# A change to a kernel

A Trainium2 kernel in Tile. Each change is traced through the code before it is run; then its result is given, and at the end why.

## The inputs

From the reference program:

~~~python
D_MODEL = 1024
BATCH = 1
SEQ = 512
DEPTH = 1
CTX_LEN = 256
GRID_W = 64
CHUNK = 128
RET_HEADS = 4
RET_DK = 256
RET_DV = 256
RET_W = RET_HEADS * RET_DK
ML_HEADS = 4
ML_DK = 256
ML_DV = 256
ML_W = ML_HEADS * ML_DK
CONV_W = 3
N_ML_GATES = 4 * ML_HEADS
N_GROUPS = 4
EXP_PER_GROUP = 8
N_EXPERTS = N_GROUPS * EXP_PER_GROUP
TOP_K = 2
D_EXPERT = 512
MOE_BLOCK = 128
DN_ALPHA = (2 * DEPTH) ** 0.25
DN_BETA = (8 * DEPTH) ** -0.25
ROPE_BASE = 10000.0
LN_EPS = 1e-5
NEG_INF = -1e30
IN_SIZES = [RET_W, RET_W, RET_W, RET_W, ML_W, ML_W, ML_W, ML_W, N_ML_GATES, D_MODEL, D_MODEL]
IN_COLS = int(sum(IN_SIZES))
IN_SPLITS = np.cumsum(IN_SIZES)[:-1].tolist()
kernel_name = "hybrid_retention_mlstm_hmoe_dit"
F32 = jnp.float32
_first_inputs = setup_inputs
_narrow_inputs = setup_inputs
~~~

The reference program's inputs, by name, type and shape:

~~~text
x: float32 [1, 512, 1024]
c: float32 [1, 1024]
ctx: float32 [1, 256, 1024]
c_ctx: float32 [1024]
w_ada: float32 [1, 1024, 6144]
b_ada: float32 [1, 6144]
w_in: float32 [1, 1024, 10256]
b_mgate: float32 [1, 16]
ml_conv_w: float32 [1, 3, 2048]
ml_conv_b: float32 [1, 2048]
ret_decay_logit: float32 [1, 2, 4]
w_ret_branch: float32 [1, 1024, 1024]
w_ml_branch: float32 [1, 1024, 1024]
w_out: float32 [1, 1024, 1024]
ln1_g: float32 [1, 1024]
ln1_b: float32 [1, 1024]
w_rg: float32 [1, 1024, 4]
b_rg: float32 [1, 4]
w_re: float32 [1, 1024, 32]
b_re: float32 [1, 32]
w_e1: float32 [1, 32, 1024, 512]
w_e3: float32 [1, 32, 1024, 512]
w_e2: float32 [1, 32, 512, 1024]
ln2_g: float32 [1, 1024]
ln2_b: float32 [1, 1024]
~~~

## The kernel

This version passes the check below. Parts that the changes do not touch are left out, as marked.

~~~python
from contextlib import ExitStack
import numpy as np
import concourse.bass as bass
import concourse.tile as tile
from concourse import mybir
from concourse.expressions import smin
F32 = mybir.dt.float32
F32R = mybir.dt.float32r
BF = mybir.dt.bfloat16
I32 = mybir.dt.int32
AF = mybir.ActivationFunctionType
OP = mybir.AluOpType
AX = mybir.AxisListType
PSUM = bass.MemoryType.PSUM
DRAM = bass.MemoryType.DRAM
P = 128
D = 1024
T = 512
TC = 256
NK = 8
# ... lines 21 to 27 stand in the diff
BIG = 1.0e30
COL = dict(rq=0, rk=1024, rv=2048, rg=3072, mq=4096, mk=5120, mv=6144, mo=7168, mg=8192, gr=8208, gm=9232)
def constants():
    f = np.float32
    p = np.arange(P)
    t = np.arange(T)
    freq = f(10000.0) ** (-np.arange(64, dtype=f) / f(64))
    pos = np.where((p < 64)[:, None], (t // 64)[None, :], (t % 64)[None, :]).astype(f)
    ang = (pos * freq[p % 64][:, None]).astype(f)
    trig = np.concatenate([np.cos(ang), np.sin(ang)], 1).astype(f)
    dist = ((np.arange(1408) - 256 - 384)[None, :] - p[:, None]).astype(f)
    dist = np.stack([np.maximum(dist[:, 256:], 0), np.minimum(dist[:, :1152], 0)])
    q = np.arange(P)
    no = f(-BIG)
    diag_f = np.where(q[None, :] >= p[:, None], f(0), no)
    diag_b = np.where(p[:, None] > q[None, :], f(0), no)
    zero = np.zeros((P, P), f)
    pen = np.concatenate([diag_f, zero, zero, diag_b], 1).astype(f)
    small = np.concatenate([
        np.eye(P, dtype=f),
        np.broadcast_to(np.arange(1, 65, dtype=f), (P, 64)),
        (p[:, None] < q[None, :]).astype(f),
        np.broadcast_to(np.arange(32, dtype=f) * 64, (P, 32)),
# ... lines 51 to 56 stand in the diff
    nc = tc.nc
    V, S, G, PE, SP = nc.vector, nc.scalar, nc.gpsimd, nc.tensor, nc.sync
    ES = ExitStack
    def dump(name, t):
        if dbg is not None and name in dbg:
# ... lines 62 to 64 left out
    root = ES()
    const = root.enter_context(tc.tile_pool(name="const", bufs=1))
    dram = root.enter_context(tc.tile_pool(name="dram", bufs=1, space=DRAM))
    tanh_d = [dram.tile([D, T], F32, name=f"tanh_d{g}") for g in range(2)]
    br_d = [dram.tile([D, T], F32, name=f"br_d{b}") for b in range(2)]
# ... lines 70 to 75 stand in the diff
    iota = small[:, 128:192]
    w_in = I["w_in"][0]
    def rsqrt(pool, var, shape, eps, scale=1.0, tag="rs", eng=None):
        e = eng or V
        v = pool.tile(shape, F32, tag=tag + "v", name="rs_v")
        e.tensor_scalar(v, var, eps, None, op0=OP.add)
        b = pool.tile(shape, I32, tag=tag + "b", name="rs_b")
        V.tensor_scalar(b, v.bitcast(I32), 1, None, op0=OP.logical_shift_right)
        y = pool.tile(shape, F32, tag=tag + "y", name="rs_y")
        V.tensor_scalar(y.bitcast(I32), b, -1, 0x5F3759DF, op0=OP.mult, op1=OP.add)
# ... lines 86 to 102 left out
        S.activation(e, e, AF.Exp, scale=-1.0)
        z = new("z")
        V.tensor_scalar(z, e, 2.0, None, op0=OP.add)
# ... lines 106 to 112 left out
        V.scalar_tensor_tensor(w, w, 1.0, z, op0=OP.add, op1=OP.mult)
        V.tensor_scalar(z, x, 0.0, None, op0=OP.min)
# ... lines 115 to 120 left out
    up = us.enter_context(tc.tile_pool(name="u", bufs=1, side="right"))
    u_lat = [up.tile([P, NK, T], F32R, name=f"u_lat{s}") for s in range(2)]
# ... lines 123 to 129 left out
    neg = [modp.tile([8, T], F32, name=f"neg{d}") for d in range(2)]
# ... lines 131 to 134 left out
    lop = stg.enter_context(tc.tile_pool(name="lo", bufs=2))
    pj = stg.enter_context(tc.tile_pool(name="pj", bufs=2, space=PSUM))
    pq = ES()
    pac = pq.enter_context(tc.tile_pool(name="pac", bufs=4, space=PSUM))
    mod_step = fill_step = iter(())
# ... lines 140 to 145 stand in the diff
            yield
    def piece_raw(src):
        raw = rawp.tile([P, NK, 256], F32, tag="raw", name="raw")
        SP.dma_start(raw, src.rearrange("(j p) f -> p j f", p=P))
        return raw
    def piece_parts(raw, rot=False):
        hi = hip.tile([P, NK, 256], F32R, tag="hi", name="w_hi")
        lo = lop.tile([P, NK, 256], F32R, tag="lo", name="w_lo")
        for a in range(2):
# ... lines 155 to 159 left out
            S.activation(h_, r_, AF.Copy)
# ... lines 161 to 168 left out
    ahead = ready.append
# ... lines 170 to 174 left out
        PE.matmul(ps, lh, rh, start=first, stop=False)
        PE.matmul(ps, lh, rl, start=False, stop=False)
        PE.matmul(ps, ll, rh, start=False, stop=last)
    def rot_cols(b):
        return lambda a: a[:, b * P:(b + 1) * P]
    def feat(ps, w, sel, u, ks=range(NK)):
        for k in ks:
            mm3(ps, (sel(w[0][:, k, :]), sel(w[1][:, k, :])), (u[0][:, k, :], u[1][:, k, :]), k == 0, k == NK - 1)
    def tok(ps, w, u, i):
# ... lines 184 to 189 left out
    sps = st.enter_context(tc.tile_pool(name="sps", bufs=1, space=PSUM))
# ... lines 191 to 194 left out
    SP.dma_start(crow[0:8, :], I["c"][0].rearrange("(j p) -> j p", p=P))
    SP.dma_start(crow[8:16, :], I["c_ctx"].rearrange("(j p) -> j p", p=P))
    xt = {}
    def row_load(i, src):
        t = sw.tile([P, 2, D], F32, tag="xt", name="xt")
        SP.dma_start(t, src.rearrange("(i p) d -> p i d", p=P))
        xt[i], xt[i + 1] = t[:, 0, :], t[:, 1, :]
    row_load(2, I["x"][0, 0:256])
    row_load(4, I["x"][0, 256:512])
    wada, brow, raws = {}, {}, []
    for n in (0, 2, 1, 3):
        wada[n] = sw.tile([P, NK, 512], F32, tag="wada", name="wada", bufs=3)
        SP.dma_start(wada[n], I["w_ada"][0, :, n * 512:(n + 1) * 512].rearrange("(j p) f -> p j f", p=P))
        brow[n] = sw.tile([1, 512], F32, tag="brow", name="brow", bufs=3)
        SP.dma_start(brow[n], I["b_ada"][0:1, n * 512:(n + 1) * 512])
        if n == 2:
            raws = [piece_raw(columns(a, 0)) for a in ("rq", "rk")]
    row_load(0, I["ctx"][0])
    lg0 = modp.tile([P, 8], F32, name="lg0")
    SP.dma_start(lg0, I["ret_decay_logit"][0].rearrange("(o a) b -> o (a b)", o=1).to_broadcast([P, 8]))
# ... lines 215 to 233 left out
    def row_turn(tiles):
        a, b = tiles[0], tiles[1] + 1
        for j in range(0, NK, 2):
            px = pj.tile([P, 2, 2, P], F32, tag="pj", name="px")
            for jj in range(2):
                for i in range(2):
                    PE.transpose(px[:, jj, i, :], xt[tiles[i]][:, (j + jj) * P:(j + jj + 1) * P], ident)
            S.activation(xn[:, j:j + 2, a * P:b * P], px.rearrange("p j i t -> p j (i t)"), AF.Copy)
    def modulation(n):
# ... lines 243 to 249 left out
        S.activation(part, pm, AF.Copy)
        pt = sps.tile([P, 512], F32, tag="pt", name="pt")
        for k in range(4):
            PE.transpose(pt[:, k * P:(k + 1) * P], part[:, k * P:(k + 1) * P], ident)
        V.tensor_reduce(mod[:, 4 * n:4 * n + 4, :], pt.rearrange("p (t g r) -> p t r g", t=4, g=4)[:, :, 0:2, :],
                        axis=AX.X, op=OP.add)
        if n >= 2:
            V.tensor_scalar(scp[:, 4 * n - 8:4 * n - 4, :], mod[:, 4 * n:4 * n + 4, :], 1.0, None, op0=OP.add)
    def modulated(v, js):
        dst, lo, hi = ((u_lat, 256, 768), (u_ctx, 0, 256))[v]
        rest = []
        for j in js:
            uu = sw.tile([P, hi - lo], F32, tag=f"uu{v}", name="uu")
            V.tensor_scalar(uu, xn[:, j, lo:hi], scp[:, j, v:v + 1], mod[:, j, v:v + 1], op0=OP.mult, op1=OP.add)
            S.activation(dst[0][:, j, :], uu, AF.Copy)
            rest.append(lambda j=j, uu=uu: V.tensor_sub(dst[1][:, j, :], uu, f32(dst[0][:, j, :])))
            if len(rest) > 1:
                rest.pop(0)()
        rest.pop()()
    first = [[pac.tile([P, T], F32, tag="acc", name="ps_q") for b in range(2)] for a in range(2)]
    EN = mybir.EngineType
    with tc.manual_schedule(engines={EN.PE, EN.DVE, EN.Activation}):
        pc = sps.tile([P, 512], F32, tag="pt", name="pc")[:, 0:16]
        PE.transpose(pc, crow, ident[0:16, 0:16])
        S.activation(csg, pc, AF.Tanh, scale=0.5)
        V.scalar_tensor_tensor(csg, csg, 1.0, pc, op0=OP.add, op1=OP.mult)
        V.tensor_scalar(cs, csg, 0.5, None, op0=OP.mult)
        for v in range(2):
            V.tensor_copy(cst.rearrange("p j (r v) -> p v j r", v=2)[:, v],
                          cs[:, 8 * v:8 * v + 8].rearrange("p (j o) -> p j o", o=1).to_broadcast([P, NK, 16]))
# ... lines 280 to 306 left out
    V.tensor_copy(lg, log_sigmoid(sp0, lg0, [P, 8], tag="lgs"))
# ... lines 308 to 453 left out
    def turn(branch, h, qh, hn, pool):
        pt = (pool or pj).tile([P, 2, 256], F32, tag="acc" if pool else "pj", name="ps_f")
# ... lines 456 to 462 left out
        ps = pst.tile([P, 256], F32, tag="ps_s", name="ps_s")
# ... lines 464 to 467 left out
    def mod_rows():
        mw = mrs.enter_context(tc.tile_pool(name="mw", bufs=2, side="right"))
        for n in range(4):
# ... lines 471 to 479 left out
            row = mw.tile([1, D], F32, tag="mrow", name="mrow_", bufs=1)
# ... lines 481 to 487 left out
    r2 = rt_s.enter_context(tc.tile_pool(name="r2", bufs=2, reuse_waits="tile"))
# ... lines 489 to 505 left out
    def rotate(dst, off, w, pss=()):
# ... lines 507 to 512 left out
        t1 = r2.tile([P, 2, T], F32, tag="rt1", name="rt1", bufs=1)
# ... lines 514 to 527 left out
        ps = pj.tile([P, 2, TC], F32, tag="pj", name="ps_k")
# ... lines 529 to 532 left out
    def ret_att(h, dec, gate):
# ... lines 534 to 536 left out
        def front(n):
            qh, kt = units[n]
# ... lines 539 to 551 left out
        for n, (qh, kt) in enumerate(units):
# ... lines 553 to 598 left out
        S.activation(y, ps, AF.Identity, bias=cw[:, f, 3:4], scale=cw[:, f, 1:2])
# ... lines 600 to 602 left out
        S.activation(t, y, AF.Tanh, scale=(1.0 if f < 8 else 16.0))
        V.scalar_tensor_tensor(y, t, 1.0, y, op0=OP.add, op1=OP.mult)
# ... lines 605 to 631 left out
    def ml_att(h, nm, gate):
# ... lines 633 to 645 left out
        def front(n):
            qh, kt = units[n]
            ps = scores(kt, qh)
            res = []
            for d in range(2):
# ... lines 651 to 655 left out
                col = aT[:, kt, 4 * d + h:4 * d + h + 1]
# ... lines 657 to 674 left out
        for n, (qh, kt) in enumerate(units):
# ... lines 676 to 680 left out
            if kt == 0:
                acc = [[pac.tile([P, 258], F32, tag="acc", name="acc") for s in range(2)] for d in range(2)]
            res = pend.pop(n)
            for d in range(2):
                if res[d] is None:
                    continue
                hl, lo, hi = res[d]
                for s in range(2):
# ... lines 689 to 691 left out
                    last = kt == 2 + 2 * qh + s if d == 0 else kt == 5
                    PE.matmul(acc[d][s], hl[0][:, sl], v[0][:, kt, :], start=(kt == 0), stop=False)
                    PE.matmul(acc[d][s], hl[0][:, sl], v[1][:, kt, :], start=False, stop=False)
                    PE.matmul(acc[d][s], hl[1][:, sl], v[0][:, kt, :], start=False, stop=last)
            if kt == 5:
                hs = []
                for s in range(2):
# ... lines 699 to 707 left out
                    S.activation(hh, acc[0][s][:, 0:256], AF.Copy, scale=rd[:, 0:1])
                    V.scalar_tensor_tensor(hh, acc[1][s][:, 0:256], rd[:, 1:2], hh, op0=OP.mult, op1=OP.add)
                    hs.append(hh)
                finish(1, h, qh, hs, gate, EPS, False)
    b2 = ES()
    def branch_in(pool, brw, b):
        raw = brw.tile([P, NK, T], F32, tag="brw", name="brw")
        for j in range(0, NK, 2):
            SP.dma_start(raw[:, j:j + 2, :], br_d[b][j * P:(j + 2) * P, :].rearrange("(j p) t -> p j t", p=P))
        hl = [pool.tile([P, NK, T], F32R, name=f"b{b}{s}") for s in range(2)]
# ... lines 718 to 720 left out
    for h in range(H):
# ... lines 722 to 724 left out
        def fill(h=h, gate=gate):
# ... lines 726 to 730 left out
            w = piece(I["w_ret_branch"][0, :, 0:256])
# ... lines 732 to 736 left out
            for c in range(2):
                yield
                tg = att.tile([P, T], F32, tag="tg", name="tg")
                SP.dma_start(tg, tanh_d[0][c * P:(c + 1) * P, :])
                ps = pj.tile([P, T], F32, tag="pj", name="ps_b")
# ... lines 742 to 744 left out
        nxt = ready.pop()
# ... lines 746 to 749 left out
    if dbg is not None and "br0" in dbg:
# ... lines 751 to 755 left out
    y1 += [y1p.tile([P, T], F32, name=f"y1{f}") for f in range(2, NK)]
    tgp = b1.enter_context(tc.tile_pool(name="tgp", bufs=2))
    mpool = b1.enter_context(tc.tile_pool(name="mpool", bufs=1))
    def branch(b, hl, wname):
        for n in range(0 if b else 1, 4):
            w = piece(I[wname][0, :, 256 * n:256 * n + 256])
            if b == 1:
                w_out(n)
            for c in range(2):
                f = 2 * n + c
                tg = tgp.tile([P, T], F32, tag="tg", name="tg")
                SP.dma_start(tg, tanh_d[b][f * P:(f + 1) * P, :])
                ps = pj.tile([P, T], F32, tag="pj", name="ps_b")
# ... lines 769 to 782 left out
    yp = rights.enter_context(tc.tile_pool(name="yp", bufs=1, side="right"))
    y, wo = [], []
    for g in range(2):
        y.append([yp.tile([P, NK, 256], F32R, name=f"y{g}{s}") for s in range(2)])
        wo.append([yp.tile([P, NK, 512], F32R, name=f"wo{g}{s}") for s in range(2)])
    wp = ES()
    g1p = wp.enter_context(tc.tile_pool(name="g1p", bufs=1, side="right"))
    def w_out(n):
        c = slice(256 * n, 256 * n + 256)
        raw = rawp.tile([P, NK, 256], F32, tag="raw", name="raw")
        SP.dma_start(raw, I["w_out"][0, :, c].rearrange("(j p) f -> p j f", p=P))
        g1 = g1p.tile([P, 256], F32, tag="g1", name="g1")
        SP.dma_start(g1, mod_d[0, c].rearrange("(o d) -> o d", o=1).to_broadcast([P, 256]))
        S.activation(g1, g1, AF.Copy, scale=0.5)
        G.tensor_mul(raw, raw, g1.rearrange("p (o f) -> p o f", o=1).to_broadcast([P, NK, 256]))
        for k_ in range(0, NK, 2):
            split(wo[n // 2], raw[:, k_:k_ + 2, :], lambda a: a[:, k_:k_ + 2, 256 * (n % 2):256 * (n % 2) + 256])
    branch(1, mhl, "w_ml_branch")
    b1.close()
    fp.close()
# ... lines 803 to 810 stand in the diff
        slots.extend((pool, f"w{len(slots) + i}") for i in range(n))
    pieces = [(e, m) for e in range(NE) for m in range(3)]
    W = {}
    loads = []
    def load(n):
# ... lines 816 to 818 left out
        pool, tag = slots[n % sum(RING)]
        if m < 2:
            t = pool.tile([P, NK, FE], F32, tag=tag, name=f"w{m}")
            src = I[("w_e1", "w_e3")[m]][0, e].rearrange("(p j) f -> p j f", j=NK)
        else:
            t = pool.tile([P, 4, D], F32, tag=tag, name="w2")
            src = I["w_e2"][0, e].rearrange("(j p) f -> p j f", p=P)
        loads.append(SP.dma_start(t, src))
        if n >= 10:
            tc.add_manual_dep(loads[n].ins, loads[n - 3].ins.name,
                              mybir.DependencyInfo(mybir.DependencyClass.Sync, mybir.DependencyReason.DATA),
                              reason="few loads under way, so that a store never queues behind many")
        W.setdefault(e, []).append(t)
    ring_slots(RING[0], "left", root)
    po = ES()
    gps = root.enter_context(tc.tile_pool(name="gps", bufs=1, space=PSUM))
# ... lines 835 to 840 stand in the diff
        SP.dma_start(t, src.rearrange("(o d) -> o d", o=1).to_broadcast([P, D]))
        return t
    l1g = rows(xp, "l1g", I["ln1_g"][0])
    l1b = rows(xp, "l1b", I["ln1_b"][0])
    xrs = [xp.tile([P, D], F32, name=f"xr{i}") for i in range(4)]
    wr = bc.tile([P, NK, 36], F32, name="wr")
    SP.dma_start(wr[:, :, 0:4], I["w_rg"][0].rearrange("(p j) e -> p j e", j=NK))
    SP.dma_start(wr[:, :, 4:36], I["w_re"][0].rearrange("(p j) e -> p j e", j=NK))
    rb = bc.tile([P, 36], F32, name="rb")
    SP.dma_start(rb[:, 0:4], I["b_rg"][0:1, :].to_broadcast([P, 4]))
    SP.dma_start(rb[:, 4:36], I["b_re"][0:1, :].to_broadcast([P, 32]))
    rc = bc.tile([P, 192], F32, name="rc")
    SP.dma_start(rc, I["small"][:, 192:384])
    down = rc[:, 160:192]
    big = bc.tile([P, 4], F32, name="big")
    V.memset(big, -BIG)
    tri = bc.tile([P, P], BF, name="tri")
    V.tensor_copy(tri, rc[:, 0:128])
# ... lines 859 to 873 stand in the diff
        r = bc.tile([P, D], F32, name=name)
        V.tensor_copy(r.rearrange("p (j q) -> p q j", j=NK), t.rearrange("p (q j) -> p q j", j=NK))
        return r
    sh2 = permuted("sh2", mod_d[1])
    sc2 = permuted("sc2", mod_d[2])
    V.tensor_scalar(sc2, sc2, 1.0, None, op0=OP.add)
    def rsqrt1(var, eps):
        v = p2.tile([P, 1], F32, tag="rnv", name="rs_v")
        V.tensor_scalar(v, var, eps, None, op0=OP.add)
        yield
        y = p2.tile([P, 1], F32, tag="rny", name="rs_y", bufs=4)
        V.tensor_scalar(y.bitcast(I32), v.bitcast(I32), -0.5, 0x5F3759DF, op0=OP.mult, op1=OP.add)
# ... lines 886 to 902 left out
        live = dict(enumerate(gens))
# ... lines 904 to 917 left out
    onesf = bc.tile([P, P], F32, name="onesf2")
    V.memset(onesf, 1.0)
    fr = bc.tile([P, 4, NK], F32, name="fr")
    for a, src in enumerate((I["ln1_g"][0], I["ln1_b"][0], mod_d[1], mod_d[2])):
        SP.dma_start(fr[:, a, :], src.rearrange("(p j) -> p j", j=NK))
    V.tensor_scalar(fr[:, 3, :], fr[:, 3, :], 1.0, None, op0=OP.add)
    def each(a, js):
        return fr[:, a, js].rearrange("p (j o) -> p j o", o=1).to_broadcast([P, 4, 36])
    pc = pr.tile([P, 144], F32, tag="ps_l", name="ps_c")
    for hf in range(2):
        js = slice(4 * hf, 4 * hf + 4)
        R = p2.tile([P, D], F32, tag="up", name="R")[:, 0:576].rearrange("p (j a e) -> p j a e", j=4, a=4)
        G.tensor_mul(R[:, :, 3, :], wr[:, js, :], each(2, js))
        G.tensor_mul(R[:, :, 2, :], wr[:, js, :], each(3, js))
        G.tensor_mul(R[:, :, 0, :], R[:, :, 2, :], each(1, js))
        G.tensor_mul(wr[:, js, :], R[:, :, 2, :], each(0, js))
# ... lines 934 to 937 left out
    C = bc.tile([P, 4, 36], F32, name="C")
    V.tensor_copy(C.rearrange("p a e -> p (a e)"), pc)
    V.tensor_add(C[:, 3, :], C[:, 3, :], rb)
    def over(a, t, n):
        return a.rearrange("p (t o) -> p t o", o=1).to_broadcast([P, t, n])
    def first_max(src, nt, n, tag):
        m = p2.tile([P, 2], F32, tag="m" + tag, name="m")[:, 0:nt]
        V.reduce_max(m, src, axis=AX.X)
        yield
        c = p2.tile([P, 2, n], F32, tag="c" + tag, name="c", bufs=1)[:, 0:nt]
        for t in range(nt):
            V.scalar_tensor_tensor(c[:, t, :], src[:, t, :], m[:, t:t + 1], down[:, 0:n], op0=OP.is_equal, op1=OP.mult)
        yield
        mx = p2.tile([P, 2], F32, tag="mx" + tag, name="mx")[:, 0:nt]
        V.reduce_max(mx, c, axis=AX.X)
        yield
        return m, c, mx
    def route(i, nt, lt):
        ts = slice(i, i + nt)
# ... lines 957 to 962 left out
        le = p2.tile([P, 2, NE], F32, tag="le", name="le", bufs=1)[:, 0:nt]
        V.tensor_add(le.rearrange("p t (g e) -> p t g e", g=4), lt[:, :, 4:36].rearrange("p t (g e) -> p t g e", g=4),
                     out_[:, 0:nt].rearrange("p t (g o) -> p t g o", o=1).to_broadcast([P, nt, 4, 8]))
        yield
        Ef = Ea[:, ts]
        m1, c, mx = yield from first_max(le, nt, NE, "1")
        V.tensor_tensor(Ef[:, :, 0, :], c, over(mx, nt, NE), op=OP.is_equal)
# ... lines 970 to 972 left out
        m2_, c, mx = yield from first_max(le, nt, NE, "2")
        V.tensor_tensor(Ef[:, :, 1, :], c, over(mx, nt, NE), op=OP.is_equal)
        yield
        V.tensor_add(Eb[:, ts, :], Ef[:, :, 0, :], Ef[:, :, 1, :])
        ps = pr.tile([P, 2, NE], F32, tag="ps_r", name="ps_r")[:, 0:nt]
# ... lines 978 to 982 left out
        def ranked():
            V.scalar_tensor_tensor(rm[:, ts, :], ps, 1.0, Eb[:, ts, :], op0=OP.add, op1=OP.mult)
            rr = p2.tile([P, 2, 2, NE], F32, tag="rr", name="rr", bufs=1)[:, 0:nt]
            yield
            V.tensor_mul(rr, Ef, ps.rearrange("p t (o e) -> p t o e", o=1).to_broadcast([P, nt, 2, NE]))
            yield
            V.tensor_reduce(rank[:, ts, :], rr, axis=AX.X, op=OP.add)
        def weights():
# ... lines 991 to 998 left out
            V.reduce_sum(sm, ex, axis=AX.X)
# ... lines 1000 to 1004 left out
            V.tensor_scalar(wk[:, ts, 0], sm, 1.0 / ALPHA, None, op0=OP.mult)
            yield
            V.tensor_mul(wk[:, ts, 1], wk[:, ts, 0], ed)
        return counted, ranked, weights
    for i in range(4):
        SP.dma_start(xrs[i], I["x"][0, i * P:(i + 1) * P, :])
    for n in range(RING[0]):
        load(n)
    def affine(z, st, dst, gain, bias, by=lambda a: a):
        mv, rs = st
        V.scalar_tensor_tensor(by(dst), z, mv[:, 0:1], by(gain), op0=OP.subtract, op1=OP.mult)
        V.scalar_tensor_tensor(dst, dst, rs, bias, op0=OP.mult, op1=OP.add)
    def affine_a(z, st, dst, gain, bias, by=lambda a: a, eng=G):
        mv, rs = st
        nb = p2.tile([P, 1], F32, tag="nb", name="nb")
        V.scalar_tensor_tensor(nb, mv[:, 0:1], -1.0, rs, op0=OP.mult, op1=OP.mult)
# ... lines 1021 to 1037 stand in the diff
            pso[i, c] = gps.tile([P, 512], F32, tag=f"g{2 * i % 4 + c}", name="ps_o")
        for kt in ks:
            mm3(pso[i, c], [a[:, kt, i % 2 * P:i % 2 * P + P] for a in y[i // 2]], [a[:, kt, :] for a in wo[c]],
                kt == 0, kt == NK - 1)
    def residual(i, c):
# ... lines 1043 to 1045 left out
        z = xrs[i]
# ... lines 1047 to 1050 left out
    def turn(i):
        zj = xrs[i].rearrange("p (q j) -> p j q", j=NK)
        for b in range(2):
            ps = pr.tile([P, 512], F32, tag="ps_t", name="ps_t", bufs=2)
            for j in range(4):
                PE.transpose(ps[:, j * P:(j + 1) * P], zj[:, 4 * b + j, :], ident)
            ZT[i, b] = ps
    def row_logits(i, b):
        zT = p2.tile([P, 4, P], F32, tag="zT", name="zT", bufs=1)
        S.activation(zT, ZT[i, b], AF.Copy)
# ... lines 1061 to 1064 left out
    def norm1(i):
        affine(xrs[i], ONE[i], xrs[i], l1g, l1b)
        BN[i] = bn_of(xrs[i], "2")
    def norm1_steps(i):
        mv, rs = ONE[i]
        z = xrs[i]
        V.scalar_tensor_tensor(z, z, mv[:, 0:1], l1g, op0=OP.subtract, op1=OP.mult)
        yield
        V.scalar_tensor_tensor(z, z, rs, l1b, op0=OP.mult, op1=OP.add)
        yield
        BN[i] = bn_of(z, "2")
    def keep(i):
        S.dma_start(x1_d[i * P:(i + 1) * P, :], xrs[i])
# ... lines 1078 to 1088 left out
    def new_up(i):
        UP[i] = p2.tile([P, D], F32, tag="up", name="up")
    def norm2(i, fn, js=slice(0, NK), **kw):
        c = slice(js.start * P, js.stop * P)
        fn(xrs[i].rearrange("p (q j) -> p q j", j=NK)[:, :, js], TWO[i], UP[i][:, c], sc2[:, c], sh2[:, c],
           lambda a: a.rearrange("p (j q) -> p q j", q=P), **kw)
# ... lines 1095 to 1109 stand in the diff
        def last_half(i):
            yield from residual(i, 1)
            yield from first_norm(i)
        def second(i):
            TWO[i] = yield from aggregate(BN[i])
# ... lines 1115 to 1128 left out
        keep(0)
# ... lines 1130 to 1137 left out
        part_1(0, G)
# ... lines 1139 to 1142 left out
        keep(1)
        part_2(0, G)
# ... lines 1145 to 1159 left out
        part_1(1, G)
# ... lines 1161 to 1163 left out
        keep(2)
        cnt0()
        part_2(1, G)
# ... lines 1167 to 1174 left out
        run(residual(3, 1))
        turn(3)
        row_logits(3, 0)
        row_logits(3, 1)
        run(first_norm(3), second(2), logits(2, lt2[:, 0, :]), wts0())
# ... lines 1180 to 1188 stand in the diff
            yield from second(3)
            yield from logits_a(3)
            yield
            yield from logits_b(3, lt3[:, 0, :])
        (cnt2, rank2, wts2), *_ = run(route(2, 1, lt2), last_norm())
# ... lines 1194 to 1205 stand in the diff
        cnt3()
# ... lines 1207 to 1215 stand in the diff
    for b in range(4):
        PE.matmul(cp, ones, Eb[:, b, :], start=(b == 0), stop=(b == 3))
    cnt = moec.tile([P, NE], I32, name="cnt")
    V.tensor_copy(cnt, cp)
    nblk = moec.tile([P, NE], I32, name="nblk")
    V.tensor_scalar(nblk, cnt, 31, None, op0=OP.add)
    V.tensor_scalar(nblk, nblk, 5, None, op0=OP.logical_shift_right)
    wp.close()
    rights.close()
    ring_slots(RING[1], "right", root)
    po.close()
    mo = ES()
    ring_slots(RING[2], "left", mo)
    mr = mo.enter_context(tc.tile_pool(name="mr", bufs=2, side="right", reuse_waits="tile"))
    mb = mo.enter_context(tc.tile_pool(name="mb", bufs=2, reuse_waits="tile"))
    m1p = mo.enter_context(tc.tile_pool(name="m1p", bufs=1, reuse_waits="tile"))
    hps = mo.enter_context(tc.tile_pool(name="hps", bufs=2, space=PSUM))
# ... lines 1233 to 1257 stand in the diff
            tc.declare_no_dep(o.ins, q_.ins, reason="each slot has its own rows")
# ... lines 1259 to 1266 stand in the diff
        return t
    def turned(h):
        pt = tps.tile([P, 512], F32, tag="tp", name="ps_ht")[:, 0:P].rearrange("p (c s) -> p c s", c=2)
        for c in range(2):
            PE.transpose(pt[:, c, :], h[:, c * P:(c + 1) * P], ident[0:64, 0:64])
# ... lines 1272 to 1282 stand in the diff
    def output_q(h, w2, yq):
        hT = turned(h)
        py = yps.tile([P, 512], F32, tag="py", name="ps_y")
        for kt in range(4):
            for a in range(4):
# ... lines 1288 to 1342 stand in the diff
        nil = m1p.tile([P, NE], F32, tag="nil", name="nil")
# ... lines 1344 to 1351 stand in the diff
        for a, src in enumerate((eoff, obase)):
            V.tensor_mul(rr, E8, src.rearrange("p (o e) -> p o e", o=1).to_broadcast([P, 8, NE]))
            V.reduce_sum(sel[:, a, :], rr, axis=AX.X)
        r8 = rank.rearrange("p i k -> p (i k)")
        V.scalar_tensor_tensor(sel[:, 1, :], sel[:, 1, :], -64.0, sel[:, 0, :], op0=OP.add, op1=OP.subtract)
        V.tensor_scalar(sel[:, 2, :], r8, 63.5, None, op0=OP.is_gt)
# ... lines 1358 to 1363 stand in the diff
            n = nb
# ... lines 1365 to 1388 stand in the diff
    def slot(n, name):
        pool, tag = slots[n % sum(RING)]
        return pool.tile([P, 4, D], F32, tag=tag, name=name)
    x1 = slot(96, "x1")
    SP.dma_start(x1, x1_d.rearrange("(i p) d -> p i d", p=P))
    l2 = slot(97, "l2")
    for a, name in enumerate(("ln2_g", "ln2_b")):
        SP.dma_start(l2[:, a, :], I[name][0:1, :].to_broadcast([P, D]))
    ys = [slot(98 + k, "ys") for k in range(2)]
    p2 = mb
    dg = l2[:, 2, :].rearrange("p (a q) -> p a q", q=P)
    for i in range(4):
        for k in range(2):
            V.tensor_scalar(dg[:, 2 * i + k, :], ident, wk[:, i, k:k + 1], None, op0=OP.mult)
    for i in range(4):
        for k in range(2):
            G.indirect_dma_start(out=ys[k][:, i, :], out_offset=None, in_=y_d,
                                 in_offset=bass.IndirectOffsetOnAxis(ap=yrow[:, i, k:k + 1], axis=0),
                                 bounds_check=64 * NE + 1535, oob_is_err=False)
    zs = []
    for i in range(4):
        banks = ((gps, "g0"), (gps, "g1")), ((gps, "g2"), (gps, "g3")), ((hps, "ph"), (hps, "ph")), ((yps, "py"), (tps, "tp"))
        zs.append([pool.tile([P, 512], F32, tag=tag, name="ps_z") for pool, tag in banks[i]])
        for c, ps in enumerate(zs[i]):
            PE.matmul(ps, ident, x1[:, i, 512 * c:512 * c + 512], start=True, stop=False)
    def total(i):
# ... lines 1415 to 1417 left out
        if i == 0:
            for c, ps in enumerate(zs[i]):
                h = slice(512 * c, 512 * c + 512)
                V.scalar_tensor_tensor(x1[:, i, h], ys[1][:, i, h], wk[:, i, 1:2], ps, op0=OP.mult, op1=OP.add)
            zs[i] = [x1[:, i, 0:512], x1[:, i, 512:1024]]
        bn = p2.tile([P, 2, 6], F32, tag="bn", name="bn")
        for c, ps in enumerate(zs[i]):
# ... lines 1425 to 1427 left out
        if i == 3:
            for c, ps in enumerate(zs[i]):
                h = slice(512 * c, 512 * c + 512)
                V.scalar_tensor_tensor(x1[:, i, h], ps, mv[:, 0:1], l2[:, 0, h], op0=OP.subtract, op1=OP.mult)
            for c in range(2):
                h = slice(512 * c, 512 * c + 512)
                V.scalar_tensor_tensor(x1[:, i, h], x1[:, i, h], rs, l2[:, 1, h], op0=OP.mult, op1=OP.add)
                SP.dma_start(out[i * P:(i + 1) * P, h], x1[:, i, h])
# ... lines 1436 to 1438 left out
        for c, ps in enumerate(zs[i]):
            S.activation(x1[:, i, 512 * c:512 * c + 512], ps, AF.Identity, bias=nb, scale=rs)
    def finish_row(i):
        for c in range(2):
            h = slice(512 * c, 512 * c + 512)
            z = x1[:, i, h]
            V.tensor_mul(z, z, l2[:, 0, h])
            yield
            G.tensor_add(z, z, l2[:, 1, h])
# ... lines 1448 to 1454 left out
    root.close()
# ... lines 1456 to 1458 left out
def kernel(**inputs):
# ... lines 1460 to 1463 left out
    for name, a in [(n, inputs[n]) for n in _INS] + list(constants().items()):
        a = np.ascontiguousarray(a)
        arrays[f"in_{name}_dram"] = a
        aps[name] = nc.dram_tensor(f"in_{name}_dram", a.shape, mybir.dt.from_np(a.dtype), kind="ExternalInput").ap()
    out = nc.dram_tensor("out_0_dram", (T, D), F32, kind="ExternalOutput").ap()
# ... lines 1469 to 1471 left out
    return np.asarray(r.results[0]["out_0_dram"]).reshape(1, T, D)
~~~

## The check

Each version is built for the chip and then run in the instruction-level simulator with its race detector on. The run must end, and the outputs must be finite and agree with the reference within bounds. A version can fail by a data race, a semaphore race, a deadlock, NaN or inf, wrong values, a read of memory that it has not written, or a refusal by the build. The simulator fills memory that was never written with NaN and refuses most reads of bytes that still belong to an earlier tile. Tile gives a tile its slot at its first write; tiles of one tag take their slots in the order in which the code first writes them, while other ready work may be reordered; a deadlock over slots is found when the kernel is built.

## Change 1, to the kernel above

~~~diff
--- before.py
+++ after.py
@@ -21,7 +21,8 @@
 H = 4
 NE = 32
 FE = 512
-RING = (2, 6, 2)
+RING = (2, 6, 3)
+NC = 112
 YB = 2
 ALPHA = 2.0 ** 0.25
 EPS = 1e-5
@@ -51,6 +52,8 @@
         np.broadcast_to(np.arange(32, 0, -1, dtype=f), (P, 32)),
         (p[:, None] <= q[None, :]).astype(f),
         (p[:, None] >= q[None, :]).astype(f),
+        (4 * (128 * np.arange(4)[None, :] + p[:, None])).astype(f),
+        (p[:, None] // 32).astype(f),
     ], 1).astype(f)
     return {"trig": trig, "dist": dist, "pen": pen, "small": np.ascontiguousarray(small)}
 def build(tc, I, out, dbg=None):
@@ -70,6 +73,8 @@
     mod_d = dram.tile([4, D], F32, name="mod_d")
     x1_d = dram.tile([T, D], F32, name="x1_d")
     y_d = dram.tile([NE * 64 + 1536, D], F32, name="y_d")
+    u_d = dram.tile([4 * T, 256], F32, name="u_d")
+    inv_d = dram.tile([32 * NC, 1], I32, name="inv_d")
     small = const.tile([P, 192], F32, name="small")
     SP.dma_start(small, I["small"][:, 0:192])
     ident = small[:, 0:128]
@@ -140,6 +145,7 @@
     def y_fill():
         plain = modp.tile([P, P], F32, name="plain")
         V.tensor_scalar(plain, aT[:, 0, 0:1].to_broadcast([P, P]), 0.0, 0.0, op0=OP.min, op1=OP.max)
+        SP.dma_start(inv_d.rearrange("(s c) o -> s (c o)", c=NC), plain[0:32, 0:NC].bitcast(I32))
         for a in range(28):
             SP.dma_start(y_d[P * a:P * a + P, :].rearrange("p (a f) -> p a f", f=P),
                          plain.rearrange("p (o f) -> p o f", o=1).to_broadcast([P, NK, P]))
@@ -803,8 +809,6 @@
     stg.close()
     pa.close()
     moec = root.enter_context(tc.tile_pool(name="moec", bufs=1))
-    u2p = root.enter_context(tc.tile_pool(name="u2p", bufs=1))
-    u2 = [u2p.tile([P, 4, D], BF, name=f"u2{s}") for s in range(3)]
     slots = []
     def ring_slots(n, side, stack):
         pool = stack.enter_context(tc.tile_pool(name=f"ring{len(slots)}", bufs=1, side=side, reuse_waits="tile"))
@@ -835,6 +839,7 @@
     pr = po.enter_context(tc.tile_pool(name="pr", bufs=1, space=PSUM))
     xp = po.enter_context(tc.tile_pool(name="xp", bufs=1))
     bc = po.enter_context(tc.tile_pool(name="bc", bufs=1))
+    u2 = [bc.tile([P, 4, D], BF, name=f"u2{s}") for s in range(3)]
     p2 = po.enter_context(tc.tile_pool(name="p2", bufs=2))
     def rows(pool, name, src):
         t = pool.tile([P, D], F32, name=name)
@@ -859,15 +864,19 @@
     ones = bc.tile([P, P], BF, name="ones")
     V.memset(ones, 1.0)
     Eb = bc.tile([P, 4, NE], BF, name="Eb")
-    rm = moec.tile([P, 4, NE], F32, name="rm")
+    rm = bc.tile([P, 4, NE], F32, name="rm")
     wk = moec.tile([P, 4, 2], F32, name="wk")
     rank = moec.tile([P, 4, 2], F32, name="rank")
     yrow = moec.tile([P, 4, 2], I32, name="yrow")
     Ea = moec.tile([P, 4, 2, NE], F32, name="Ea")
     obase = moec.tile([P, NE], F32, name="obase")
-    orow = moec.tile([P, NE], I32, name="orow")
+    ocol = moec.tile([P, NE], I32, name="ocol")
     eoff = moec.tile([P, NE], F32, name="eoff")
     SP.dma_start(eoff, I["small"][:, 320:352])
+    own = moec.tile([P, 5], F32, name="own")
+    SP.dma_start(own, I["small"][:, 640:645])
+    owni = moec.tile([P, 5], I32, name="owni")
+    V.tensor_copy(owni, own)
     def permuted(name, src):
         t = p2.tile([P, D], F32, tag="up", name="rw")
         SP.dma_start(t, src.rearrange("(o d) -> o d", o=1).to_broadcast([P, D]))
@@ -1021,17 +1030,14 @@
         S.activation(by(dst), z, AF.Identity, bias=nb, scale=rs)
         G.tensor_mul(dst, dst, gain)
         eng.tensor_add(dst, dst, bias)
-    def xg_banks(GN, n):
-        ts = [gps.tile([P, NK // n, GN, 64], F32, tag=f"g{a}", name="xg") for a in range(n)]
-        return ts
     def one_hot(sg, i, e, GN):
         V.tensor_tensor(sg, iota[:, 0:64].rearrange("p (o s) -> p o s", o=1).to_broadcast([P, GN, 64]),
                         rm[:, i, e:e + GN].rearrange("p (e o) -> p e o", o=1).to_broadcast([P, GN, 64]), op=OP.is_equal)
     def gather_of(xg, sg, i):
         for j in range(NK):
             for s_ in range(3):
-                PE.matmul(xg[j // 4][:, j % 4], u2[s_][:, i, j * P:(j + 1) * P], sg,
-                          start=(i == 0 and s_ == 0 and j % 4 == 0), stop=(i == 3 and s_ == 2 and j % 4 == 3))
+                PE.matmul(xg[j // 2][:, j % 2], u2[s_][:, i, j * P:(j + 1) * P], sg,
+                          start=(i == 0 and s_ == 0 and j % 2 == 0), stop=(i == 3 and s_ == 2 and j % 2 == 1))
     BN, ONE, TWO, LT, UP, LP, ZT, pso = {}, {}, {}, {}, {}, {}, {}, {}
     def product(i, c, ks):
         if ks[0] == 0:
@@ -1095,15 +1101,16 @@
     def part_1(i, eng, js=slice(0, NK)):
         c = slice(js.start * P, js.stop * P)
         S.activation(u2[0][:, i, c], UP[i][:, c], AF.Copy)
-        eng.tensor_sub(UP[i][:, c], UP[i][:, c], u2[0][:, i, c])
+        S.dma_start(u_d[4 * P * i:4 * P * i + 4 * P, :].rearrange("(p a) f -> p (a f)", a=4)[:, c], UP[i][:, c])
+        eng.tensor_sub(xrs[i][:, c], UP[i][:, c], u2[0][:, i, c])
     def part_2(i, eng, js=slice(0, NK)):
         c = slice(js.start * P, js.stop * P)
-        S.activation(u2[1][:, i, c], UP[i][:, c], AF.Copy)
-        eng.tensor_sub(u2[2][:, i, c], UP[i][:, c], u2[1][:, i, c])
+        S.activation(u2[1][:, i, c], xrs[i][:, c], AF.Copy)
+        eng.tensor_sub(u2[2][:, i, c], xrs[i][:, c], u2[1][:, i, c])
     lt01 = p2.tile([P, 2, 36], F32, tag="lt", name="lt")
     lt2 = p2.tile([P, 1, 36], F32, tag="lt1", name="lt1")
     lt3 = p2.tile([P, 1, 36], F32, tag="lt1", name="lt1")
-    sg0 = bc.tile([P, 4, 2, 64], BF, name="sg0")
+    sg0 = bc.tile([P, 4, 4, 64], BF, name="sg0")
     with tc.manual_schedule(engines={EN.PE, EN.DVE, EN.Activation, EN.Pool}):
         def first_norm(i):
             ONE[i] = yield from aggregate(BN[i])
@@ -1180,9 +1187,9 @@
         new_up(2)
         norm2(2, affine_a)
         part_1(2, G)
-        xg = xg_banks(2, 2)
+        xg = [gps.tile([P, 2, 4, 64], F32, tag=f"g{a}", name="xg") for a in range(4)]
         for b in range(2):
-            one_hot(sg0[:, b], b, 0, 2)
+            one_hot(sg0[:, b], b, 0, 4)
         gather_of(xg, sg0[:, 0], 0)
         def last_norm():
             yield from norm1_steps(3)
@@ -1194,12 +1201,13 @@
         cnt2()
         gather_of(xg, sg0[:, 1], 1)
         part_2(2, G)
+        keep(3)
         new_up(3)
         lo, hi = slice(0, 5), slice(5, 8)
         norm2(3, affine_a, hi)
         norm2(3, affine, lo)
         run(rank2())
-        one_hot(sg0[:, 2], 2, 0, 2)
+        one_hot(sg0[:, 2], 2, 0, 4)
         gather_of(xg, sg0[:, 2], 2)
         part_1(3, V, lo)
         (cnt3, rank3, wts3), = run(route(3, 1, lt3))
@@ -1207,9 +1215,8 @@
         part_2(3, V, lo)
         part_1(3, G, hi)
         part_2(3, G, hi)
-        keep(3)
         run(rank3())
-        one_hot(sg0[:, 3], 3, 0, 2)
+        one_hot(sg0[:, 3], 3, 0, 4)
         gather_of(xg, sg0[:, 3], 3)
         run(wts2(), wts3())
     cp = pr.tile([P, 512], F32, tag="ps_t", name="ps_c", bufs=2)[:, 0:NE]
@@ -1233,25 +1240,25 @@
     tps = mo.enter_context(tc.tile_pool(name="tps", bufs=1, space=PSUM))
     yps = mo.enter_context(tc.tile_pool(name="yps", bufs=1, space=PSUM))
     g2q = m1p.tile([P, 256], F32, name="g2q")
-    rme = m1p.tile([P, 4, 2], F32, name="rme")
     scat = []
-    def gather(e, GN):
-        sg = m1p.tile([P, 4, 4, 64], BF, tag="sg", name="sg")[:, :, 0:GN]
-        for i in range(4):
-            one_hot(sg[:, i], i, e, GN)
-        xg = xg_banks(GN, 4 if GN == 4 else 2)
-        step = NK // len(xg)
-        for j in range(NK):
-            for i in range(4):
-                for s_ in range(3):
-                    PE.matmul(xg[j // step][:, j % step], u2[s_][:, i, j * P:(j + 1) * P], sg[:, i],
-                              start=(i == 0 and s_ == 0), stop=(i == 3 and s_ == 2))
-        return xg
-    def slots_in(xg, n, GN):
-        xT = mb.tile([P, NK, 64], F32, tag="xT", name="xT")
-        step = 4 if GN == 2 else 2
-        for j in range(0, NK, step):
-            V.tensor_copy(xT[:, j:j + step, :], xg[j // step][:, :, n, :])
+    def slots_of(b):
+        return mb.tile([P, 2, 4, 32], F32, tag=f"xT{b}", name="xT", bufs=1 if b else 2)
+    def slots_in(n, b):
+        xT = slots_of(b)
+        for a in range(4):
+            V.tensor_copy(xT[:, :, a, :], xg[a][:, :, n, 32 * b:32 * b + 32])
+        return xT
+    def fetch(at, tag, bufs):
+        xr = mr.tile([P, 256], F32, tag=tag, name="xr", bufs=bufs)
+        G.indirect_dma_start(out=xr, out_offset=None, in_=u_d, in_offset=bass.IndirectOffsetOnAxis(ap=at, axis=0),
+                             bounds_check=4 * T - 1, oob_is_err=False)
+        return xr
+    def facing(xr, b, pool, tag):
+        pt = pool.tile([P, 512], F32, tag=tag, name="ps_x")[:, 0:256].rearrange("p (c q) -> p c q", c=2)
+        for c in range(2):
+            PE.transpose(pt[:, c, :], xr[:, c * P:(c + 1) * P], ident)
+        xT = slots_of(b)
+        V.tensor_copy(xT.rearrange("p c a s -> p c (a s)"), pt)
         return xT
     def stored(o):
         for q_ in scat:
@@ -1259,8 +1266,7 @@
         scat.append(o)
     def gated(tag):
         return mr.tile([64, 256], F32, tag=tag, name=tag, bufs=1)
-    def swiglu(ps, t=None):
-        t = gated("t") if t is None else t
+    def swiglu(ps, t):
         S.activation(t, ps[0:64, 0:256], AF.Tanh, scale=0.5)
         V.scalar_tensor_tensor(t, t, 1.0, ps[0:64, 0:256], op0=OP.add, op1=OP.mult)
         V.scalar_tensor_tensor(t, t, 0.5, ps[64:128, 0:256], op0=OP.mult, op1=OP.mult)
@@ -1272,11 +1278,11 @@
         hT = mb.tile([P, 2, 64], F32, tag="hT", name="hT", bufs=4)
         S.activation(hT, pt, AF.Copy)
         return hT
-    def hidden_q(x, w, b=0, t=None):
+    def hidden_q(x, w, t):
         ps = hps.tile([P, 512], F32, tag="ph", name="ps_h")
         for kt in range(NK):
             for a in range(4):
-                PE.matmul(ps[32 * a:32 * a + 32, 0:256], x[:, kt, 32 * b:32 * b + 32],
+                PE.matmul(ps[32 * a:32 * a + 32, 0:256], x[:, kt % 2, kt // 2, :],
                           w[a // 2][:, kt, 256 * (a % 2):256 * (a % 2) + 256],
                           start=(kt == 0), stop=(kt == NK - 1))
         return swiglu(ps, t)
@@ -1288,55 +1294,35 @@
                 PE.matmul(py[32 * a:32 * a + 32, 0:256], hT[:, kt % 2, 32 * (kt // 2):32 * (kt // 2) + 32],
                           w2[:, kt, 256 * a:256 * a + 256], start=(kt == 0), stop=(kt == 3))
         V.tensor_mul(yq, py[:, 0:256], g2q)
-    def more(b, xT):
-        sb = m1p.tile([P, 4, 64], BF, tag="sb", name="osb")
-        V.tensor_tensor(sb, iota[:, 0:64].rearrange("p (o s) -> p o s", o=1).to_broadcast([P, 4, 64]),
-                        rme[:, :, b:b + 1].to_broadcast([P, 4, 64]), op=OP.is_equal)
-        ps = hps.tile([P, 512], F32, tag="ph", name="ps_or").rearrange("p (j s) -> p j s", j=NK)
-        for j in range(NK):
-            for i in range(4):
-                for s_ in range(3):
-                    PE.matmul(ps[:, j], u2[s_][:, i, j * P:(j + 1) * P], sb[:, i],
-                              start=(i == 0 and s_ == 0), stop=(i == 3 and s_ == 2))
-        S.copy(xT[:, 0:4], ps[:, 0:4])
-        V.tensor_copy(xT[:, 4:8], ps[:, 4:8])
-    def several(e, w, n, xT, yq):
-        for b in range(2):
-            V.tensor_scalar(rme[:, :, b:b + 1], rm[:, :, e:e + 1], -64.0 * (b + 1), None, op0=OP.add)
-        base = nc.values_load(orow[0:1, e:e + 1], min_val=64 * NE, max_val=64 * NE + 1024)
-        def some(b, row):
-            y = yq[:, b, :]
-            output_q(hidden_q(xT, w, b), w[2], y)
+    def several(e, w, n, yq):
+        base = nc.values_load(ocol[0:1, e:e + 1], min_val=2 * NE, max_val=2 * NE + 32)
+        def some(col):
+            ix = mr.tile([P, 1], I32, tag="ix", name="ix", bufs=2)
+            G.tensor_copy(ix, inv[:, bass.ds(col, 1)])
+            x = facing(fetch(ix, "xr2", 2), 2, tps, "tp")
+            output_q(hidden_q(x, w, gated("t")), w[2], yq)
             for a in range(4):
-                stored(G.dma_start(y_d[bass.ds(row, 32), 256 * a:256 * a + 256], y[32 * a:32 * a + 32, :]))
+                stored(G.dma_start(y_d[bass.ds(col * 32, 32), 256 * a:256 * a + 256], yq[32 * a:32 * a + 32, :]))
         tc.mark_branch_hint_location(f"more{e}d", smin(n >> 2, 1), engines={EN.PE})
-        more(0, xT)
-        some(0, base)
+        some(base)
         with tc.If(n > 3, label=f"more{e}d"):
-            some(1, base + 32)
+            some(base + 1)
             with tc.If(n > 4):
-                more(1, xT)
-                some(0, base + 64)
+                some(base + 2)
                 with tc.If(n > 5):
-                    some(1, base + 96)
+                    some(base + 3)
                     with tc.If(n > 6):
-                        V.tensor_scalar(rme, rme, -64.0, None, op0=OP.add)
-                        with tc.For_i(6, n, 2) as i:
-                            V.tensor_scalar(rme, rme, -64.0, None, op0=OP.add)
-                            more(0, xT)
-                            for b in range(2):
-                                some(b, base + i * 32 - 64 + 32 * b)
+                        with tc.For_i(6, n) as i:
+                            some(base + i - 2)
     issue = ES()
     issue.enter_context(tc.manual_schedule(engines={EN.SP}))
     for n in range(RING[0], sum(RING)):
         load(n)
     for b in range(4):
         SP.dma_start(g2q[32 * b:32 * b + 32, :], mod_d[3, 256 * b:256 * b + 256].rearrange("(o d) -> o d", o=1).to_broadcast([32, 256]))
-    groups = {0: 2, 2: 2, **{e: 4 for e in range(4, NE, 4)}}
-    start, GN = 0, 2
     nb = nc.values_load(nblk[0:1, 0:1], min_val=0, max_val=16)
     with tc.manual_schedule(engines={EN.DVE}):
-        xnext = slots_in(xg, 0, 2)
+        xnext = slots_in(0, 0)
         ov = m1p.tile([P, NE], F32, tag="ov", name="ov")
         V.tensor_scalar(ov, nblk, -2.0, 0.0, op0=OP.add, op1=OP.max)
         V.scalar_tensor_tensor(ov, ov, 0.5, ov, op0=OP.is_gt, op1=OP.add)
@@ -1344,8 +1330,8 @@
         V.memset(nil, 0.0)
         V.tensor_tensor_scan(obase, ov, nil, 0.0, op0=OP.add, op1=OP.add)
         V.tensor_sub(obase, obase, ov)
+        V.tensor_scalar(ocol, obase, 2.0 * NE, None, op0=OP.add)
         V.tensor_scalar(obase, obase, 32.0, 64.0 * NE, op0=OP.mult, op1=OP.add)
-        V.tensor_copy(orow, obase)
         sel = m1p.tile([P, 3, 8], F32, name="sel")
         rr = mr.tile([P, 8, NE], F32, tag="yq", name="rr", bufs=1)
         E8 = Ea.rearrange("p i k e -> p (i k) e")
@@ -1358,6 +1344,25 @@
         V.tensor_mul(sel[:, 1, :], sel[:, 1, :], sel[:, 2, :])
         V.tensor_add(sel[:, 0, :], sel[:, 0, :], sel[:, 1, :])
         V.tensor_add(yrow.rearrange("p i k -> p (i k)"), sel[:, 0, :], r8)
+        rb8 = m1p.tile([P, 8], I32, name="rb8")
+        V.tensor_copy(rb8, r8)
+        V.tensor_scalar(rb8, rb8, 5, None, op0=OP.logical_shift_right)
+        V.tensor_scalar(sel[:, 0, :], sel[:, 0, :], 1.0 / 32, None, op0=OP.mult)
+        V.scalar_tensor_tensor(sel[:, 0, :], r8, float(NC), sel[:, 0, :], op0=OP.mult, op1=OP.add)
+        pos = m1p.tile([P, 8], I32, name="pos")
+        V.scalar_tensor_tensor(pos, rb8, 1.0 - 32 * NC, sel[:, 0, :], op0=OP.mult, op1=OP.add)
+    tok = []
+    for n in range(8):
+        q_ = G.indirect_dma_start(out=inv_d, out_offset=bass.IndirectOffsetOnAxis(ap=pos[:, n:n + 1], axis=0),
+                                  in_=owni[:, n // 2:n // 2 + 1], in_offset=None, bounds_check=32 * NC - 1, oob_is_err=False)
+        for o in tok:
+            tc.declare_no_dep(q_.ins, o.ins, reason="each assignment has its own slot")
+        tok.append(q_)
+    inv = m1p.tile([P, NC], I32, name="inv")
+    for a in range(4):
+        G.dma_start(inv[32 * a:32 * a + 32, :], inv_d.rearrange("(s c) o -> s (c o)", c=NC))
+    V.tensor_tensor(inv, inv, owni[:, 4:5].to_broadcast([P, NC]), op=OP.add)
+    xr = {e: fetch(inv[:, 2 * e:2 * e + 1], "xr", 2) for e in (4, 5)}
     with tc.manual_schedule(engines={EN.PE}):
         for e in range(NE):
             w = W.pop(e)
@@ -1365,24 +1370,25 @@
             if e + 1 < NE:
                 nb = nc.values_load(nblk[0:1, e + 1:e + 2], min_val=0, max_val=16)
             yt = mr.tile([P, 512], F32, tag="yt", name="yt", bufs=YB)
-            yq = mr.tile([P, 2, 256], F32, tag="yq", name="yq", bufs=1)
+            yq = mr.tile([P, 256], F32, tag="yq", name="yq", bufs=1)
             xT = xnext
             tc.mark_branch_hint_location(f"more{e}a", smin(n >> 1, 1), engines={EN.PE})
-            t0 = hidden_q(xT, w, 0, gated("t0"))
-            if e + 1 in groups:
-                start = e + 1
-                GN = groups[start]
-                xg = gather(start, GN)
+            t0 = hidden_q(xT, w, gated("t0"))
+            if e + 1 < 4:
+                xnext = slots_in(e + 1, 0)
+            elif e + 1 < NE:
+                xnext = facing(xr.pop(e + 1), 0, *((tps, "tp") if e == 3 else (gps, f"g{e % 4}")))
+                if e + 3 < NE:
+                    xr[e + 3] = fetch(inv[:, 2 * e + 6:2 * e + 7], "xr", 2)
             output_q(t0, w[2], yt[:, 0:256])
             stored(S.dma_start(y_d[e * 64:e * 64 + 32, :].rearrange("s (a f) -> a s f", a=4), yt[:, 0:256]))
-            if e + 1 < NE:
-                xnext = slots_in(xg, e + 1 - start, GN)
             with tc.If(n >= 2, label=f"more{e}a"):
                 tc.mark_branch_hint_location(f"more{e}c", smin(n // 3, 1), engines={EN.PE})
-                output_q(hidden_q(xT, w, 1, gated("t1")), w[2], yt[:, 256:512])
+                x1 = slots_in(e, 1) if e < 4 else facing(fetch(inv[:, 2 * e + 1:2 * e + 2], "xr1", 1), 1, tps, "tp")
+                output_q(hidden_q(x1, w, gated("t1")), w[2], yt[:, 256:512])
                 stored(S.dma_start(y_d[e * 64 + 32:e * 64 + 64, :].rearrange("s (a f) -> a s f", a=4), yt[:, 256:512]))
                 with tc.If(n > 2, label=f"more{e}c"):
-                    several(e, w, n, xT, yq)
+                    several(e, w, n, yq)
             for m in range(3):
                 load(3 * e + m + sum(RING))
     issue.close()
~~~

### Trace

1. The diff, hunk by hunk.
- `RING = (2, 6, 3)`, `NC = 112`: one more 16 KiB weight slot in `mo`; `sum(RING)` is 11.
- `small` gains columns 640:645 (4·token for four tiles, then `p // 32`).
- New DRAM tiles `u_d` [2048, 256] and `inv_d` [3584, 1]; `y_fill` zeroes `inv_d`.
- `u2` and `rm` move into `bc`; `orow` becomes `ocol`; `own`, `owni` are added.
- `xg` becomes four banks g0..g3, experts 0 to 3; `sg0` grows to four experts.
- `part_1` stores `UP` to `u_d` and puts the remainder into `xrs[i]`; `keep(3)` moves up.
- `gather`, `more`, `rme` go; `fetch`, `facing` and a reworked `several` come.
- Position arithmetic, eight scatters into `inv_d`, the `inv` load, and a new expert loop.

2. Constants. The old widths are 128+64+128+32+32+128+128 = 640, so `I["small"][:, 640:645]` holds exactly the new columns. `owni[:, i]` is 4(128i+p), at most 2044, exact in fp32 and after `tensor_copy` to I32. This closes.

3. Zero fill. `plain` is min(x,0) then max(.,0), so its bits are zero, and `plain[0:32, 0:NC].bitcast(I32)` is 32 × 112 words, all 3584 of `inv_d`. Is any index in `inv_d` unwritten? No: an unassigned slot reads index 0, a real row of `u_d`.

4. `xrs` as scratch. Does `tensor_sub(xrs[i][:, c], ...)` destroy x1 before it is stored? `keep(0)`, `keep(1)` and `keep(2)` stand before `part_1` of the same index, and `keep(3)` now stands before `new_up(3)`. For i=3, `norm2` reads `xrs[3]` with stride 8 for both `hi` and `lo`, so an early contiguous write would spoil both halves. Both calls precede `part_1(3, V, lo)`, and Tile orders the write behind those reads and the `keep` DMA. `last_norm` has finished the row. This closes on printed order.

5. `u_d` layout. Rows 4·token+a, with `"(p a) f -> p (a f)"`, receive `UP` columns j·128+q, so a = j//2 and f = (j%2)·128+q. The chunks `lo` (0:640) and `hi` (640:1024) cover the row. The DMA reads `UP` and nothing overwrites `UP` in `part_1` any more. The "up" slot is reused only after this read, through Tile's release.

6. `gather_of`. Bank a holds j=2a and 2a+1, each 4·64 = 256 fp32, so the bank is full at 512. At i=0, j=0, s_=0 `start` clears the bits. At j=1 `start` is false, yet its columns have clear bits, so they are overwritten. The Trainium skill's PSUM page states that a matmul without `first_mm` overwrites where the bit is clear. At i=1..3 everything accumulates. g2 and g3 last held `pso[3, c]`, whose `run(residual(3, 1))` comes earlier. This closes.

7. Positions. `sel0` is 64e, or obase−64 when r>63; both are multiples of 32. The wanted index is (r%32)·NC + sel0/32 + r//32. The code gives r·112 + sel0/32 + rb·(1−3584). For e=3, r=40: 4480+6−3583 = 903, and 8·112+7 = 903. For r=70 and overflow prefix 0: obase=2048, sel0=1984, column 62+2=64; 7840+62−7166 = 736 = 6·112+64. Values remain far below 2^24. `ocol` takes the unscaled `obase` before the line that scales it, so 64+prefix agrees.

8. Scatters. n = 2i+k matches `r8`'s "(i k)", and `owni[:, n // 2]` is tile i. Each (token, k) has its own expert and rank, so indices are distinct inside each DMA and across all eight. `declare_no_dep` removes only the edges among them. Does the read of `inv_d` wait for all eight? Tile records each scatter as a writer of `inv_d`, and the declaration names scatter pairs only, not the reads. If the tracker kept only the last writer, the first seven would be unordered with the read. The printed `stored` pattern on `y_d` has dynamic stores to one tensor under the same declaration, but an indirect write may be tracked differently. No printed line shows a dropped edge; a residual risk stays.

9. `inv`. Four 32-partition loads plus `owni[:, 4:5]` give 4·token + p//32, at most 2047 = `bounds_check`. Fetched row 32a+s holds block a of slot s. `facing` transposes two 128-column halves, giving [q, c, 32a+s]; `hidden_q` reads `x[:, kt % 2, kt // 2, :]`, hence j = 2a+c = kt. `slots_in` writes the same order from `xg[a]`.

10. Expert loop. e=0..2: `slots_in(e+1, 0)`. e=3: `xr.pop(4)` through `tps`, because `xg` is still read by `slots_in(3, 1)` in the If; then `fetch(inv[:, 12:13])` for expert 6. e=4: expert 5 in g0, `xg` finished. e=28 fetches 31; e=30 pops 31. `xr` has two slots and each fetch follows the transposes freeing one. On "tp" at e=3, the transposes, the V copy, then `turned` run in written order. Could the one-slot "tp" deadlock? The V copy depends only on those transposes, so no.

11. `several`. Blocks 2, 3, 4, 5 use `base`..`base + 3`; i≥6 uses `base + i - 2`. The column limit is 96+13 = 109 < 112, and rows end at 3520 ≤ 3584. `ix` is an SBUF-to-SBUF GpSimd copy, legal there. Overflow reservations: 15 experts at 65 rows reserve 30 blocks, two at 512 reserve 30, within 32.

12. Names. `tok = []` rebinds the earlier function; its uses belong to projections already traced. `xg_banks`, `rme`, `orow`, `groups` have no printed reader left. With 11 slots, pieces 96..99 go to slots 8, 9, 10, 0, whose last owners are pieces 85..88, finished earlier. `n >= 10` makes load 10 wait on load 7, which exists.

13. Space. During `mo`: 11 × 16384 = 180224, const and `moec` about 2.6 KB, `mr` about 13.4 KB, `mb` about 6.5 KB, `m1p` about 2 KB; near 204.7 KB of about 212,800 bytes. During `po` growth is 1024 for `sg0` plus 64. Printed tiles: right 32768+65536+1024 = 99328; left 768+1824+32768+24576 (`xp`)+39424 (`bc`) = 99360; `p2` printed about 13.1 KB. That is about 211.8 KB, and left-out small `p2` tiles add perhaps 1 KB, so it is near the limit. The total cannot be completed from printed lines; a refusal is possible but not shown.

14. Engines. The int32 add of `inv` runs on VectorE and is exact for these values. `rb8`'s shift takes I32, as `nblk`'s does. PSUM stays at 4+2+1+1 = 8 banks. DMA touches only SBUF and DRAM.

15. Weighing. No step reached a certain fault. The riskiest new access is the read of `inv_d` after eight mutually undeclared scatters; `declare_no_dep` names only scatter pairs, with distinct `pos`, and step 8's residual risk stays. Next is the tight `po` space. The forecast is a pass, with a build refusal and a race as the leading alternatives.

Verdict before the run: it passes the check (chance of passing: 62 in 100).

### Result

The version passed the check. It also gave the right result on a Trainium2 chip.

## Why change 1 passed

A near version deadlocked:

~~~text
DeadlockException: Deadlock detected!
Tile xT_10254 (needed by I-10248, BassTileConditionalBlock from kernel.py::1385) is waiting for a slot of tag 'xT' (without tag= or offset=, a tile's tag is its name) of pool 'mb' (bufs=3); only 1 of that tag's slots is held (by xT_10219), but this control-flow block can't start until as many are free as its body uses.
Tile xr_11952 (needed by I-11955, InstDMACopy from kernel.py::1253) is waiting for a slot of tag 'xr' (without tag= or offset=, a tile's tag is its name) of pool 'mr' (bufs=2); all of that tag's slots are held by xr_10151, xr_10155.
[cut]
~~~

From that version to this one:

~~~diff
--- before.py
+++ after.py
@@ -1242,8 +1242,8 @@
     g2q = m1p.tile([P, 256], F32, name="g2q")
     scat = []
-    def slots_of():
-        return mb.tile([P, 2, 4, 32], F32, tag="xT", name="xT", bufs=3)
+    def slots_of(b):
+        return mb.tile([P, 2, 4, 32], F32, tag=f"xT{b}", name="xT", bufs=1 if b else 2)
     def slots_in(n, b):
-        xT = slots_of()
+        xT = slots_of(b)
         for a in range(4):
             V.tensor_copy(xT[:, :, a, :], xg[a][:, :, n, 32 * b:32 * b + 32])
@@ -1254,9 +1254,9 @@
                              bounds_check=4 * T - 1, oob_is_err=False)
         return xr
-    def facing(xr, pool, tag):
+    def facing(xr, b, pool, tag):
         pt = pool.tile([P, 512], F32, tag=tag, name="ps_x")[:, 0:256].rearrange("p (c q) -> p c q", c=2)
         for c in range(2):
             PE.transpose(pt[:, c, :], xr[:, c * P:(c + 1) * P], ident)
-        xT = slots_of()
+        xT = slots_of(b)
         V.tensor_copy(xT.rearrange("p c a s -> p c (a s)"), pt)
         return xT
@@ -1300,5 +1300,5 @@
             ix = mr.tile([P, 1], I32, tag="ix", name="ix", bufs=2)
             G.tensor_copy(ix, inv[:, bass.ds(col, 1)])
-            x = facing(fetch(ix, "xr2", 2), tps, "tp")
+            x = facing(fetch(ix, "xr2", 2), 2, tps, "tp")
             output_q(hidden_q(x, w, gated("t")), w[2], yq)
             for a in range(4):
@@ -1378,5 +1378,5 @@
                 xnext = slots_in(e + 1, 0)
             elif e + 1 < NE:
-                xnext = facing(xr.pop(e + 1), *((tps, "tp") if e == 3 else (gps, f"g{e % 4}")))
+                xnext = facing(xr.pop(e + 1), 0, *((tps, "tp") if e == 3 else (gps, f"g{e % 4}")))
                 if e + 3 < NE:
                     xr[e + 3] = fetch(inv[:, 2 * e + 6:2 * e + 7], "xr", 2)
@@ -1385,5 +1385,5 @@
             with tc.If(n >= 2, label=f"more{e}a"):
                 tc.mark_branch_hint_location(f"more{e}c", smin(n // 3, 1), engines={EN.PE})
-                x1 = slots_in(e, 1) if e < 4 else facing(fetch(inv[:, 2 * e + 1:2 * e + 2], "xr1", 1), tps, "tp")
+                x1 = slots_in(e, 1) if e < 4 else facing(fetch(inv[:, 2 * e + 1:2 * e + 2], "xr1", 1), 1, tps, "tp")
                 output_q(hidden_q(x1, w, gated("t1")), w[2], yt[:, 256:512])
                 stored(S.dma_start(y_d[e * 64 + 32:e * 64 + 64, :].rearrange("s (a f) -> a s f", a=4), yt[:, 256:512]))
~~~

The easiest place to break is slot supply around `with tc.If(n >= 2, label=f"more{e}a")`. The rule comes from the message: such a block "can't start until as many are free as its body uses".

In the near version one tag `xT` with `bufs=3` served three users: `xT`/`xnext` outside the block, `x1` inside it, and `x` in `some`. When the block was to start, one slot was held by `xT_10219`, likely the `xnext` for the following expert. That tile is released only after the following `hidden_q`, and `tc.manual_schedule(engines={EN.PE})` keeps this behind the block. Two slots were free, so the body must have counted more; the message prints no number. The stalled `xr_11952` is likely downstream: `xr_10151` and `xr_10155` match the two prefetches for experts 4 and 5, whose transposes lie further on.

The passing line is `tag=f"xT{b}", name="xT", bufs=1 if b else 2`. Tag `xT0` carries only the outside pair. `xT1` and `xT2` are written and read only inside the block, so no later expert's tile holds them when it starts, and repeated `some` calls take turns on `xT2`. The old `xT` is read only by the first `hidden_q`, before the block; the block reads `x1`.

The trace in hindsight. The pass was reached without testing what the near run shows. Step 10 is the deciding step and is false at "the V copy depends only on those transposes": `V.tensor_copy(xT.rearrange("p c a s -> p c (a s)"), pt)` is also the first write of a tile from `slots_of(b)`, so it needs a free `xT0` slot. Its deadlock question looked at "tp" alone; the block's demand on the `xT` tags was never counted. The recounted positions (903 and 736), limits (109, 3520, 2047) and slots 8, 9, 10, 0 hold. The result settles step 8's doubt about reads of `inv_d` and step 13's `po` space; both had rested on unseen tracker behaviour or left-out `p2` tiles. The passing version has neither fault.

To carry over. When a change adds tiles inside a `tc.If`, count per tag the slots its body uses against those held by tiles prefetched for work after the block, and give the body its own tags where they collide.
